# First-pair forget-gate broadcast moved on chip, with mixer-output splits and first residual tile rebalanced across engines

A Trainium2 kernel in raw Bass, reviewed for correctness before it was run.

## The reference

~~~python
import jax, jax.numpy as jnp
from jax import lax
import numpy as np
D_MODEL = 2048
BATCH = 1
SEQ = 512
DEPTH = 1
CHUNK = 64
D_MIX = D_MODEL
N_ATTN_HEADS = 16
HEAD_DIM = 64
D_ATTN = N_ATTN_HEADS * HEAD_DIM
D_RNN = D_MIX - D_ATTN
N_RNN_BLOCKS = 16
RNN_BLOCK = D_RNN // N_RNN_BLOCKS
RNN_CONV_W = 4
RG_C = 8.0
D_FF = 3 * D_MODEL
FFN_CONV_W = 3
Q_BLOCK = 128
EPS = 1e-6
D_IN = 3 * D_ATTN + N_ATTN_HEADS + 2 * D_RNN
SPLITS = (D_ATTN, 2 * D_ATTN, 3 * D_ATTN, 3 * D_ATTN + N_ATTN_HEADS, 3 * D_ATTN + N_ATTN_HEADS + D_RNN)
kernel_name = "fox_rglru_hymba_sandwich_block"
def rmsnorm(x, g):
    xf = x.astype(jnp.float32)
    y = xf * lax.rsqrt(jnp.mean(xf * xf, axis=-1, keepdims=True) + EPS)
    return (y * g.astype(jnp.float32)).astype(x.dtype)
def causal_dwconv(x, w, b):
    K = w.shape[0]
    S = x.shape[1]
    xp = jnp.pad(x, ((0, 0), (K - 1, 0), (0, 0)))
    return sum(xp[:, k:k + S] * w[k] for k in range(K)) + b
def forgetting_attention(q, k, v, log_f):
    S = q.shape[1]
    c = jnp.cumsum(log_f, axis=1).transpose(0, 2, 1)
    scale = HEAD_DIM ** -0.5
    outs = []
    for i in range(S // Q_BLOCK):
        q0 = i * Q_BLOCK
        kv_len = q0 + Q_BLOCK
        qb = q[:, q0:kv_len].astype(jnp.float32)
        kb = k[:, :kv_len].astype(jnp.float32)
        vb = v[:, :kv_len].astype(jnp.float32)
        logits = (jnp.einsum('bqhd,bkhd->bhqk', qb, kb) * scale
                  + c[:, :, q0:kv_len, None] - c[:, :, None, :kv_len])
        qpos = q0 + jnp.arange(Q_BLOCK)
        kpos = jnp.arange(kv_len)
        logits = jnp.where(kpos[None, :] <= qpos[:, None], logits, -jnp.inf)
        p = jax.nn.softmax(logits, axis=-1)
        outs.append(jnp.einsum('bhqk,bkhd->bqhd', p, vb).astype(v.dtype))
    return jnp.concatenate(outs, axis=1)
def rg_lru(x, w_a, b_a, w_x, b_x, lam):
    B, S, _ = x.shape
    xf = x.astype(jnp.float32)
    xb = xf.reshape(B, S, N_RNN_BLOCKS, RNN_BLOCK)
    r = jax.nn.sigmoid(jnp.einsum('bsni,nij->bsnj', xb, w_a.astype(jnp.float32)).reshape(B, S, D_RNN) + b_a)
    i_g = jax.nn.sigmoid(jnp.einsum('bsni,nij->bsnj', xb, w_x.astype(jnp.float32)).reshape(B, S, D_RNN) + b_x)
    log_a = -RG_C * r * jax.nn.softplus(-lam.astype(jnp.float32))
    a = jnp.exp(log_a)
    mult = jnp.sqrt(-jnp.expm1(2.0 * log_a))
    mult = jnp.where(jnp.arange(S)[None, :, None] == 0, 1.0, mult)
    bterm = mult * i_g * xf
    def combine(left, right):
        a1, b1 = left
        a2, b2 = right
        return a1 * a2, a2 * b1 + b2
    _, h = lax.associative_scan(combine, (a, bterm), axis=1)
    return h.astype(x.dtype)
def hybrid_mixer(h, w_in, b_forget, conv_rnn_w, conv_rnn_b, w_rg_a, b_rg_a, w_rg_x, b_rg_x,
                 rg_lambda, norm_attn_out, norm_rnn_out, w_out):
    B, S, _ = h.shape
    proj = h @ w_in
    q, k, v, f_logit, x_rnn, g_rnn = jnp.split(proj, SPLITS, axis=-1)
    q = q.reshape(B, S, N_ATTN_HEADS, HEAD_DIM)
    k = k.reshape(B, S, N_ATTN_HEADS, HEAD_DIM)
    v = v.reshape(B, S, N_ATTN_HEADS, HEAD_DIM)
    log_f = jax.nn.log_sigmoid((f_logit + b_forget).astype(jnp.float32))
    y_attn = forgetting_attention(q, k, v, log_f).reshape(B, S, D_ATTN)
    x_rnn = causal_dwconv(x_rnn, conv_rnn_w, conv_rnn_b)
    y_rnn = rg_lru(x_rnn, w_rg_a, b_rg_a, w_rg_x, b_rg_x, rg_lambda) * jax.nn.gelu(g_rnn)
    y = jnp.concatenate([rmsnorm(y_attn, norm_attn_out), rmsnorm(y_rnn, norm_rnn_out)], axis=-1)
    return y @ w_out
def conv_gated_mlp(h, w_gate, w_up, conv_ffn_w, conv_ffn_b, w_down):
    g = causal_dwconv(h @ w_gate, conv_ffn_w, conv_ffn_b)
    return (jax.nn.gelu(g) * (h @ w_up)) @ w_down
def setup_inputs(seed: int = 0) -> dict:
    key = jax.random.key(seed)
    ks = jax.random.split(key, 24)
    f32 = jnp.float32
    nrm = lambda k, shape, s: jax.random.normal(k, shape, f32) * s
    gain = lambda k, shape: 1.0 + 0.02 * jax.random.normal(k, shape, f32)
    L = DEPTH
    u = jax.random.uniform(ks[10], (L, D_RNN), f32, 0.9, 0.999)
    a0 = u ** (1.0 / RG_C)
    rg_lambda = jnp.log(a0) - jnp.log1p(-a0)
    return {
        "x": jax.random.normal(ks[0], (BATCH, SEQ, D_MODEL), f32),
        "norm_mix_pre": gain(ks[1], (L, D_MODEL)),
        "w_in": nrm(ks[2], (L, D_MODEL, D_IN), D_MODEL ** -0.5),
        "b_forget": 2.0 + 0.5 * jax.random.normal(ks[3], (L, N_ATTN_HEADS), f32),
        "conv_rnn_w": nrm(ks[4], (L, RNN_CONV_W, D_RNN), RNN_CONV_W ** -0.5),
        "conv_rnn_b": nrm(ks[5], (L, D_RNN), 0.01),
        "w_rg_a": nrm(ks[6], (L, N_RNN_BLOCKS, RNN_BLOCK, RNN_BLOCK), RNN_BLOCK ** -0.5),
        "b_rg_a": nrm(ks[7], (L, D_RNN), 0.01),
        "w_rg_x": nrm(ks[8], (L, N_RNN_BLOCKS, RNN_BLOCK, RNN_BLOCK), RNN_BLOCK ** -0.5),
        "b_rg_x": nrm(ks[9], (L, D_RNN), 0.01),
        "rg_lambda": rg_lambda,
        "norm_attn_out": gain(ks[11], (L, D_ATTN)),
        "norm_rnn_out": gain(ks[12], (L, D_RNN)),
        "w_out": nrm(ks[13], (L, D_MIX, D_MODEL), D_MIX ** -0.5),
        "norm_mix_post": gain(ks[14], (L, D_MODEL)),
        "norm_ffn_pre": gain(ks[15], (L, D_MODEL)),
        "w_gate": nrm(ks[16], (L, D_MODEL, D_FF), D_MODEL ** -0.5),
        "w_up": nrm(ks[17], (L, D_MODEL, D_FF), D_MODEL ** -0.5),
        "conv_ffn_w": nrm(ks[18], (L, FFN_CONV_W, D_FF), FFN_CONV_W ** -0.5),
        "conv_ffn_b": nrm(ks[19], (L, D_FF), 0.01),
        "w_down": nrm(ks[20], (L, D_FF, D_MODEL), D_FF ** -0.5),
        "norm_ffn_post": gain(ks[21], (L, D_MODEL)),
    }
def reference(x, norm_mix_pre, w_in, b_forget, conv_rnn_w, conv_rnn_b, w_rg_a, b_rg_a, w_rg_x,
              b_rg_x, rg_lambda, norm_attn_out, norm_rnn_out, w_out, norm_mix_post, norm_ffn_pre,
              w_gate, w_up, conv_ffn_w, conv_ffn_b, w_down, norm_ffn_post):
    for l in range(DEPTH):
        h = rmsnorm(x, norm_mix_pre[l])
        y = hybrid_mixer(h, w_in[l], b_forget[l], conv_rnn_w[l], conv_rnn_b[l], w_rg_a[l], b_rg_a[l],
                         w_rg_x[l], b_rg_x[l], rg_lambda[l], norm_attn_out[l], norm_rnn_out[l], w_out[l])
        x = x + rmsnorm(y, norm_mix_post[l])
        h = rmsnorm(x, norm_ffn_pre[l])
        y = conv_gated_mlp(h, w_gate[l], w_up[l], conv_ffn_w[l], conv_ffn_b[l], w_down[l])
        x = x + rmsnorm(y, norm_ffn_post[l])
    return x
_drawn_inputs = setup_inputs
def setup_inputs(seed=0):
    import zlib
    import numpy as np
    out = dict(_drawn_inputs(seed))
    spreads = {}
    factors = {'b_rg_a': 26.838,
     'b_rg_x': 8.0,
     'norm_attn_out': 16.333,
     'norm_rnn_out': 17.232,
     'norm_mix_post': 3.389,
     'norm_ffn_pre': 3.309,
     'conv_ffn_b': 22.862,
     'norm_ffn_post': 16.402}
    for name, (base, spread) in spreads.items():
        noise = np.random.default_rng([zlib.crc32(name.encode()), seed]).standard_normal(out[name].shape)
        drawn = base * np.exp(spread * noise) if base else spread * noise
        out[name] = __import__('jax').numpy.asarray(drawn.astype(out[name].dtype))
    for name, factor in factors.items():
        out[name] = (out[name] * factor).astype(out[name].dtype)
    return out
~~~

## The kernel before

This version passed the check below.

Parts that the change does not touch are left out, as marked.

~~~python
from contextlib import ExitStack
import concourse.bass as bass
from concourse import mybir
F32 = mybir.dt.float32
F32R = mybir.dt.float32r
ALU = mybir.AluOpType
ACT = mybir.ActivationFunctionType
AXX = mybir.AxisListType.X
P = 128
S = 512
D = 2048
KT = D // P
DA = 1024
NP = DA // P
HD = 64
RG_C = 8.0
FF = 3 * D
FT = FF // P
QT = S // P
UK = 8
UW = UK * P
EPS = 1e-6
SCALE = HD ** -0.5
NEG = -1e30
PER_PAIR = 10
U_MIX = 2
U_OUT = U_MIX + PER_PAIR * NP
U_FF = U_OUT + 2 * KT
U_DOWN = U_FF + 4 * FT
GROUPS = 4
PER_GROUP = FT // 2
NU = U_DOWN + GROUPS * PER_GROUP
COLS = {}
# ... lines 34 to 38 left out
    _n += _w
NPAR = _n
S_SEGS = [(3, 0, 0, 0), (2, 1, 0, 512), (0, 1, 384, 896), (1, 2, 0, 1024)]
S_COL = {q: c for q, _, _, c in S_SEGS}
T_SEGS = [(0, 0, 0, 0), (1, 1, 0, 512), (3, 1, 384, 896), (2, 2, 0, 1024)]
T_COL = {j: c for j, _, _, c in T_SEGS}
T_BANKS = [(0, 512), (512, 512), (1024, 256)]
CAUSAL = 1280
X_CHUNKS = ((0, 1), (1, 4), (4, 8), (8, 10), (10, 12), (12, 14), (14, KT))
Y_ORDER = (0, 8, 1, 2, 9, 3, 10, 4, 11, 5, 12, 6, 13, 14, 7, 15)
Y_POOL = (8, 9, 10, 11, 12, 13, 14)
Y_VECTOR = tuple(k for k in range(KT) if k not in Y_POOL)
AFTER_Y = KT + len(Y_VECTOR)
OUT_POOL = 5
LOG1P = [1.0 / n for n in (15, 13, 11, 9, 7, 5, 3)]
def word(t):
    return t.bitcast(F32)
def at_least(eng, sem, value):
    if isinstance(value, int) and value <= 0:
        return
    eng.wait_ge(sem, value)
class Chain:
    def __init__(self, eng, sem):
        self.eng, self.sem, self.base, self.n = eng, sem, 0, 0
    def __call__(self, instruction):
        self.n += 1
        instruction.then_inc(self.sem, 1)
        self.eng.wait_ge(self.sem, self.base + self.n)
    def loop(self, i, links):
        self.start, self.links = self.base + self.n, links
# ... lines 69 to 72 left out
def block_kernel(nc, xT, par_d, weights, gate_w, out):
    negc_d = nc.dram_tensor("negc", [2 * NP, S], F32, kind="Internal").ap()
    x1_d = nc.dram_tensor("x1_spill", [P, KT, S], F32, kind="Internal").ap()
    with ExitStack() as ctx:
        def sb_in(stack, name, shape, dt=F32):
            return stack.enter_context(nc.sbuf_tensor(name, [P, *shape], dt))
        def sb(name, shape, dt=F32):
            return sb_in(ctx, name, shape, dt)
        def sem(name):
            return ctx.enter_context(nc.semaphore(name))
# ... lines 83 to 94 left out
        banks = [ctx.enter_context(nc.psum_tensor(f"bank{i}", [P, S], F32)) for i in range(8)]
        PJ, SB, PT = banks[0:2], banks[2:5], banks[5:8]
        DOWN_BANKS = (banks[4:8], banks[0:4])
# ... lines 98 to 122 left out
        q_lo = sb_in(mix, "q_lo", [S], F32R)
        k_hi = sb_in(mix, "k_hi", [S], F32R)
        k_lo = sb_in(mix, "k_lo", [S], F32R)
        v_hi = sb_in(mix, "v_hi", [QT, P], F32R)
        v_lo = sb_in(mix, "v_lo", [QT, P], F32R)
        pt_hi = [sb_in(mix, f"pt_hi{e}", [CAUSAL], F32R) for e in range(2)]
        pt_lo = [sb_in(mix, f"pt_lo{e}", [CAUSAL], F32R) for e in range(2)]
        sm = sb_in(mix, "sm", [CAUSAL])
        negc = sb_in(mix, "negc_sb", [2, S])
        gw = sb_in(mix, "gw", [2, P])
        gw_hi = sb_in(mix, "gw_hi", [2, P], F32R)
        gw_lo = sb_in(mix, "gw_lo", [2, P], F32R)
        stats = sb_in(mix, "stats", [3, QT])
        lam4 = sb_in(mix, "lam4", [NP])
        lam8 = sb_in(mix, "lam8", [NP])
        lt = sb_in(mix, "lt", [6, NP])
        mask = sb_in(mix, "mask", [P])
        acc_b = sb_in(mix, "acc_b", [S])
        mix.close()
# ... lines 142 to 157 left out
        h_hi = (sb_in(ffn, "h_hi0", [2 * S], F32R), h_hi1)
        h_lo = (sb_in(ffn, "h_lo0", [2 * S], F32R), h_lo1)
        ffn.close()
        tail = ExitStack()
        yd_last = sb_in(tail, "yd_last", [4, S])
        sq_last = sb_in(tail, "sq_last", [4, S])
        tail.close()
        names = """par_landed hi_done split_done unit_used consts_set zeros_set
            act_hi_done act_split rnn_split sq_done sq_added sq_added_b sums_cleared sum_done std_done rms_set
            f_taken f_negabs f_exp negc_ready negc_stored negc_landed lam_negabs lam_exp lam_ready
            gw_landed gw_hi_done gw_split q_taken q_hi_done q_split k_taken k_hi_done k_split
            v_taken vt_done v_hi_done v_split x_taken xc_done xc_hi_done xc_split g_taken gel_done
            qk_done s_taken max_done exp_done probs_ready pt_done pt_hi_done pt_split pv_done ya_taken
            gates_done gates_taken gate_funcs yr_done ysq_done ynorm_ready y_scaled wo_taken o_done osq_done osum_ready
            res_landed og_scaled x1_done x1_stored x1_landed x1sq_done x1sum_ready x1sum_b_ready
            gate_taken conv_done gelu_done up_taken h_done h_hi_done h_split
            wd_taken wdsq_done wdsum_ready yd_last_done diag_done spread_done yd_scaled yd_scaled_b out_ready out_ready_b stored dve_chain""".split()
        (par_landed, hi_done, split_done, unit_used, consts_set, zeros_set,
         act_hi_done, act_split, rnn_split, sq_done, sq_added, sq_added_b, sums_cleared, sum_done, std_done, rms_set,
         f_taken, f_negabs, f_exp, negc_ready, negc_stored, negc_landed, lam_negabs, lam_exp, lam_ready,
         gw_landed, gw_hi_done, gw_split, q_taken, q_hi_done, q_split, k_taken, k_hi_done, k_split,
         v_taken, vt_done, v_hi_done, v_split, x_taken, xc_done, xc_hi_done, xc_split, g_taken, gel_done,
         qk_done, s_taken, max_done, exp_done, probs_ready, pt_done, pt_hi_done, pt_split, pv_done, ya_taken,
         gates_done, gates_taken, gate_funcs, yr_done, ysq_done, ynorm_ready, y_scaled, wo_taken, o_done, osq_done, osum_ready,
         res_landed, og_scaled, x1_done, x1_stored, x1_landed, x1sq_done, x1sum_ready, x1sum_b_ready,
         gate_taken, conv_done, gelu_done, up_taken, h_done, h_hi_done, h_split,
         wd_taken, wdsq_done, wdsum_ready, yd_last_done, diag_done, spread_done, yd_scaled, yd_scaled_b,
         out_ready, out_ready_b, stored, dve_chain) = [sem(n) for n in names]
        x_landed = [sem(f"x_landed{c}") for c in range(len(X_CHUNKS))]
# ... lines 187 to 222 left out
        def _(pool):
            pool.dma_start(gw[:], gate_w[0]).then_inc(gw_landed, 16)
            pool.memset(eps[:], EPS)
            pool.memset(ones[:], 1.0).then_inc(consts_set, 1)
            pool.memset(ident[:], 0.0).then_inc(zeros_set, 1)
            pool.memset(mask[:], 0.0).then_inc(zeros_set, 1)
            pool.memset(xr[:, 0:4], 0.0).then_inc(zeros_set, 1)
            pool.memset(acc[:], 0.0).then_inc(zeros_set, 1)
            pool.memset(acc_b[:], 0.0).then_inc(zeros_set, 1)
            pool.wait_ge(zeros_set, 5)
            pool.affine_select(out=ident[:], in_=ident[:], compare_op=ALU.not_equal, fill=1.0, base=0,
                               pattern=[[-1, P]], channel_multiplier=1).then_inc(consts_set, 1)
            pool.affine_select(out=mask[:], in_=mask[:], compare_op=ALU.is_ge, fill=NEG, base=0,
                               pattern=[[-1, P]], channel_multiplier=1).then_inc(consts_set, 1)
            for i in range(KT // 2):
                pool.wait_ge(sq_done, 2 * i + 2)
                at_least(pool, sq_added, i)
                pool.tensor_tensor(acc[:], acc[:], x_sb[:, 2 * i + 1], ALU.add).then_inc(sq_added, 1)
            pool.wait_ge(sum_done, 1)
            pool.memset(acc[:], 0.0).then_inc(sums_cleared, 1)
            pool.memset(acc_b[:], 0.0).then_inc(sums_cleared, 1)
            pool.wait_ge(negc_ready, 1)
            pool.dma_start(negc_d, tt[0:2 * NP]).then_inc(negc_stored, 16)
            pool.wait_ge(negc_stored, 16)
            pool.dma_start(negc[:], negc_d[0:2].partition_broadcast(P)).then_inc(negc_landed, 16)
            with pool.Fori(1, NP) as p:
                pool.wait_ge(gw_split, p)
                pool.dma_start(gw[:], gate_w[bass.ds(p, 1)].rearrange("a p m n -> p (a m) n")).then_inc(gw_landed, 16)
                pool.wait_ge(s_taken, p * 6)
                pool.dma_start(negc[:], negc_d[bass.ds(p * 2, 2)].partition_broadcast(P)).then_inc(negc_landed, 16)
            pool.wait_ge(ysq_done, 2 * (NP - 1))
            for k in Y_POOL:
                pool.tensor_scalar(y_t[:, k], y_t[:, k], col("g_y", k), None, ALU.mult).then_inc(y_scaled, 1)
            for k in Y_POOL:
                pool.wait_ge(act_hi_done, KT + Y_ORDER.index(k) + 1)
                pool.tensor_tensor(act_lo[:, k], y_t[:, k], word(act_hi[:, k]), ALU.subtract).then_inc(rnn_split, 1)
            pool.wait_ge(ynorm_ready, 2)
            pool.wait_ge(act_split, AFTER_Y)
            for k in range(KT):
                pool.wait_ge(unit_used, U_OUT + k)
                pool.dma_start(x1[:, k], xT[:, k]).then_inc(res_landed, 16)
            pool.wait_ge(rms_set, 4)
            with pool.Fori(0, KT) as k:
                pool.tensor_tensor(tile_of(og, k), tile_of(og, k), rms[:], ALU.mult).then_inc(og_scaled, 1)
            for k in range(1, KT // 2):
                pool.wait_ge(x1sq_done, k + 1)
                at_least(pool, x1sum_ready, k - 1)
                pool.tensor_tensor(acc[:], og[:, 0] if k == 1 else acc[:], og[:, k], ALU.add).then_inc(x1sum_ready, 1)
            pool.wait_ge(x1_stored, 16 * KT)
            for k in range(KT):
                pool.wait_ge(unit_used, U_DOWN + k)
                pool.dma_start(x1_back[:, k], x1_d[:, k]).then_inc(x1_landed, 16)
            pool.wait_ge(x1_landed, 16 * KT)
            pool.wait_ge(wdsum_ready, 1)
            pool.wait_ge(rms_set, 6)
            for k in range(OUT_POOL + 1):
                if k < OUT_POOL:
                    pool.tensor_tensor(yd[:, k], yd[:, k], rms[:], ALU.mult).then_inc(yd_scaled_b, 1)
                if k:
                    pool.wait_ge(yd_scaled_b, k)
# ... lines 283 to 285 left out
        def _(act):
            def split(u, s):
                act.wait_ge(raw_landed[s], (u - s) * 8 + 16)
                at_least(act, unit_used, u - 1)
                act.activation(w_hi[:, s], raw[:, s], ACT.Copy).then_inc(hi_done, 1)
            def split_h(n, s, ku):
                if s or not isinstance(n, int) or n:
                    act.wait_ge(unit_used, n + (U_DOWN - 1))
                act.activation(h_hi[s][:], two_tiles(h_t, ku), ACT.Copy).then_inc(h_hi_done, 1)
            def root(n, bank, dst, width=D):
                act.wait_ge(sum_done, n)
                act.activation(dst, bank[:], ACT.Sqrt, scale=1.0 / width, bias=eps[:, 0:1]).then_inc(std_done, 1)
            def column_roots(n, sums, spread):
# ... lines 299 to 301 left out
                act.wait_ge(spread_done, 1)
                act.activation(rms[:], spread[:], ACT.Copy).then_inc(rms_set, 1)
            def pt_his(n, e):
                for b, (c, w) in enumerate(T_BANKS):
                    act.wait_ge(pt_done, n * 3 + (b + 1))
                    act.activation(pt_hi[e][:, c:c + w], PT[b][:, 0:w], ACT.Copy).then_inc(pt_hi_done, 1)
            def exps(n):
                for i, (qt, _, _, c) in enumerate(S_SEGS):
# ... lines 310 to 317 left out
            def gate_functions(p):
                act.wait_ge(gates_taken, p * 2)
                act.activation(tt[:], rg[:], ACT.Tanh, scale=one_col(lam4, p - 1)).then_inc(gate_funcs, 1)
                act.activation(ae[:], rg[:], ACT.Exp, scale=one_col(lam8, p - 1)).then_inc(gate_funcs, 1)
                act.wait_ge(gate_funcs, p * 3 - 1)
                act.activation(st[:], tt[:], ACT.Sqrt).then_inc(gate_funcs, 1)
            def v_his(p):
                act.wait_ge(vt_done, p)
                act.activation(flat(v_hi), PJ[1][:], ACT.Copy).then_inc(v_hi_done, 1)
            def y_squares(p):
                act.wait_ge(ya_taken, p * 2)
# ... lines 329 to 331 left out
            def pair(p, prev):
# ... lines 333 to 348 left out
                if not prev:
                    split(u + 4, 0)
                    act.wait_ge(f_negabs, 1)
                    act.activation(w1[0:2 * NP], w1[0:2 * NP], ACT.Exp).then_inc(f_exp, 1)
                act.wait_ge(q_taken, p + 1)
                act.activation(q_hi[:], ev[:], ACT.Copy).then_inc(q_hi_done, 1)
                if prev:
                    split(u + 4, 0)
                split(u + 5, 1)
                if prev:
                    y_squares(p)
                act.wait_ge(k_taken, p + 1)
                act.activation(k_hi[:], ev[:], ACT.Copy).then_inc(k_hi_done, 1)
                act.wait_ge(gw_landed, p * 16 + 16)
                act.activation(gw_hi[:], gw[:], ACT.Copy).then_inc(gw_hi_done, 1)
                split(u + 6, 0)
                split(u + 7, 1)
                exps(p * 2)
                split(u + 8, 0)
                act.wait_ge(xc_done, p + 1)
                act.activation(xc_hi[:], xc[:], ACT.Copy).then_inc(xc_hi_done, 1)
                split(u + 9, 1)
                pt_his(p * 2, 0)
                exps(p * 2 + 1)
                split(u + 10, 0)
                act.wait_ge(g_taken, p + 1)
                act.activation(gel[:], ev[:], ACT.Gelu_apprx_tanh).then_inc(gel_done, 1)
            act.wait_ge(consts_set, 1)
            act.wait_ge(par_landed, 16)
            split(0, 0)
            for c, (k0, k1) in enumerate(X_CHUNKS):
                act.wait_ge(x_landed[c], 16)
                for k in range(k0, k1):
                    act.activation(act_hi[:, k], x_sb[:, k], ACT.Copy, scale=col("g_pre", k)).then_inc(act_hi_done, 1)
                    if k == UK - 2:
                        split(1, 1)
            def x_squares(k0, k1):
                for k in range(k0, k1):
                    act.wait_ge(act_split, k + 1)
                    act.activation(x_sb[:, k], x_sb[:, k], ACT.Square).then_inc(sq_done, 1)
            act.wait_ge(lam_negabs, 1)
            act.activation(lt[:, 1], lt[:, 0], ACT.Exp).then_inc(lam_exp, 1)
            split(2, 0)
            x_squares(0, 4)
            pair(0, False)
            act.wait_ge(lam_ready, 1)
            with act.Fori(1, NP) as p:
                pair(p, True)
            def y_hi(k):
                if k in Y_POOL:
                    act.wait_ge(y_scaled, Y_POOL.index(k) + 1)
                    act.activation(act_hi[:, k], y_t[:, k], ACT.Copy).then_inc(act_hi_done, 1)
                else:
                    act.activation(act_hi[:, k], y_t[:, k], ACT.Copy, scale=col("g_y", k)).then_inc(act_hi_done, 1)
            pt_his(2 * NP - 1, 1)
            v_his(NP)
            gates(NP)
            act.wait_ge(unit_used, U_OUT)
            for k in Y_ORDER[:5]:
                y_hi(k)
            gate_functions(NP)
            for k in Y_ORDER[5:14]:
                y_hi(k)
            act.wait_ge(ya_taken, 2 * NP)
            y_hi(NP - 1)
            split(U_OUT + 1, 1)
            act.wait_ge(yr_done, NP)
            y_hi(KT - 1)
            y_squares(NP)
            split(U_OUT + 2, 0)
            split(U_OUT + 3, 1)
# ... lines 420 to 433 left out
            with act.Fori(0, KT) as k:
                act.wait_ge(x1_done, k + 1)
                act.activation(tile_of(act_hi, k), tile_of(x1, k), ACT.Copy, scale=col("g_ffn", k)).then_inc(
                    act_hi_done, 1)
                act.activation(tile_of(og, k), tile_of(x1, k), ACT.Square).then_inc(x1sq_done, 1)
                act.dma_start(tile_of(x1_d, k), tile_of(x1, k)).then_inc(x1_stored, 16)
            def gelu_gate(j):
# ... lines 441 to 491 left out
        def _(dve):
# ... lines 493 to 504 left out
            def invert_root(n, dst, src):
                dve.wait_ge(std_done, n)
                dve.reciprocal(dst, src).then_inc(rms_set, 1)
                dve.wait_ge(rms_set, n)
            def invert_columns():
                dve.wait_ge(std_done, 4)
# ... lines 511 to 526 left out
            def lambda_terms():
                chain(dve.tensor_scalar(lt[:, 5], lam, -1.0, 0.0, ALU.mult, ALU.max))
                dve.wait_ge(lam_exp, 1)
                log1p_ratio(lt[:, 1], lt[:, 2], lt[:, 3])
                log1p_series(lt[:, 2], lt[:, 3], lt[:, 4])
                chain(dve.scalar_tensor_tensor(out=lt[:, 4], in0=lt[:, 4], scalar=2.0, in1=lt[:, 5], op0=ALU.mult,
                                               op1=ALU.add))
                dve.tensor_scalar(lam4[:], lt[:, 4], RG_C / 2, None, ALU.mult)
                dve.tensor_scalar(lam8[:], lt[:, 4], -RG_C, None, ALU.mult).then_inc(lam_ready, 1)
            H = 2 * NP
            def forget_logits():
                dve.tensor_tensor(v_t[0:H], PJ[0][0:H], rms[0:H], ALU.mult).then_inc(f_taken, 1)
                split(U_MIX + 4, 0)
                dve.wait_ge(f_taken, 1)
                chain(dve.tensor_scalar(v_t[0:H], v_t[0:H], par[0:H, COLS["b_forget"]:COLS["b_forget"] + 1], None,
                                        ALU.add))
                dve.scalar_tensor_tensor(out=w1[0:H], in0=v_t[0:H], scalar=-1.0, in1=v_t[0:H], op0=ALU.mult,
                                         op1=ALU.min).then_inc(f_negabs, 1)
            def forget_ratio():
                dve.wait_ge(f_exp, 1)
                log1p_ratio(w1[0:H], w2[0:H], rg[0:H])
            def forget_series():
                log1p_series(w2[0:H], rg[0:H], ig[0:H])
            def forget_sums():
                chain(dve.memset(st[0:H], 1.0))
                chain(dve.tensor_scalar(v_t[0:H], v_t[0:H], 0.0, None, ALU.min))
                chain(dve.scalar_tensor_tensor(out=v_t[0:H], in0=ig[0:H], scalar=-2.0, in1=v_t[0:H], op0=ALU.mult,
                                               op1=ALU.add))
                dve.tensor_tensor_scan(tt[0:H], st[0:H], v_t[0:H], 0.0, ALU.mult, ALU.subtract).then_inc(
                    negc_ready, 1)
            def pt_los(n, e):
                for b, (c, w) in enumerate(T_BANKS):
                    dve.wait_ge(pt_hi_done, n * 3 + (b + 1))
                    dve.tensor_tensor(pt_lo[e][:, c:c + w], PT[b][:, 0:w], word(pt_hi[e][:, c:c + w]),
                                      ALU.subtract).then_inc(pt_split, 1)
            def logits(n, e, p):
                if e == 0:
                    dve.wait_ge(negc_landed, p * 16 + 16)
                for i, (qt, b, bc, c) in enumerate(S_SEGS):
                    w = P * (qt + 1)
                    dve.wait_ge(qk_done, n * 3 + (b + 1))
                    ins = dve.scalar_tensor_tensor(out=sm[:, c:c + w], in0=SB[b][:, bc:bc + w], scalar=SCALE,
                                                   in1=negc[:, e, 0:w], op0=ALU.mult, op1=ALU.add)
                    if i == 1:
                        chain(ins)
                    else:
                        ins.then_inc(s_taken, 1)
                        dve.wait_ge(s_taken, n * 3 + (b + 1))
                    diag = sm[:, c + w - P:c + w]
                    chain(dve.tensor_tensor(diag, diag, mask[:], ALU.add))
                    dve.tensor_reduce(stats[:, 0, i:i + 1], sm[:, c:c + w], AXX, ALU.max, negate=True).then_inc(
                        max_done, 1)
            def probabilities(n):
# ... lines 580 to 585 left out
            def v_out(p):
                dve.wait_ge(unit_used, p * PER_PAIR + U_MIX)
                dve.tensor_tensor(v_t[:], PJ[0][:], rms[:], ALU.mult).then_inc(v_taken, 1)
            def v_los(p):
                dve.wait_ge(v_hi_done, p)
                dve.tensor_tensor(flat(v_lo), PJ[1][:], word(flat(v_hi)), ALU.subtract).then_inc(v_split, 1)
            def decay(p):
                dve.wait_ge(gate_funcs, p * 3 - 1)
# ... lines 594 to 611 left out
            def attention_out(p):
                for e in range(2):
                    dve.wait_ge(pv_done, p * 2 - 1 + e)
                    h = slice(HD * e, HD * e + HD)
                    dve.tensor_copy(tile_of(y_t, p - 1, h), PJ[e][h, :]).then_inc(ya_taken, 1)
            def add_squares(p, last=False):
                for e, a in enumerate((acc, acc_b)):
                    dve.wait_ge(ysq_done, p * 2 - 1 + e)
                    ins = dve.tensor_tensor(a[:], a[:], sq[:, e], ALU.add)
                    ins.then_inc(ynorm_ready, 1) if last else chain(ins)
            def pair(p, prev):
                u = p * PER_PAIR + U_MIX
# ... lines 624 to 636 left out
                if not prev:
                    invert_root(1, rms[:], std)
                    forget_logits()
                dve.wait_ge(unit_used, u + 2)
                dve.tensor_tensor(ev[:], SB[0][:], rms[:], ALU.mult).then_inc(q_taken, 1)
                if prev:
                    attention_out(p)
# ... lines 644 to 649 left out
                if not prev:
                    forget_ratio()
                dve.wait_ge(unit_used, u + 4)
                dve.tensor_tensor(ev[:], SB[1][:], rms[:], ALU.mult).then_inc(k_taken, 1)
                dve.wait_ge(k_hi_done, p + 1)
                dve.tensor_tensor(k_lo[:], ev[:], word(k_hi[:]), ALU.subtract).then_inc(k_split, 1)
                dve.wait_ge(gw_hi_done, p + 1)
                dve.tensor_tensor(gw_lo[:], gw[:], word(gw_hi[:]), ALU.subtract).then_inc(gw_split, 1)
                if prev:
                    add_squares(p)
                split(u + 6, 0)
                if not prev:
                    forget_series()
                    forget_sums()
                split(u + 7, 1)
                logits(p * 2, 0, p)
                probabilities(p * 2)
                split(u + 8, 0)
                dve.wait_ge(unit_used, u + 6)
                dve.tensor_tensor(xr[:, 4:], PJ[0][:], rms[:], ALU.mult).then_inc(x_taken, 1)
                dve.wait_ge(x_taken, p + 1)
                chain(dve.tensor_scalar(xc[:], xr[:, 4:4 + S], col("conv_w", p + 3 * NP), col("conv_b", p), ALU.mult,
                                        ALU.add))
                for tap in (2, 1, 0):
                    ins = dve.scalar_tensor_tensor(out=xc[:], in0=xr[:, 1 + tap:1 + tap + S],
                                                   scalar=col("conv_w", p + tap * NP), in1=xc[:], op0=ALU.mult,
                                                   op1=ALU.add)
                    chain(ins) if tap else ins.then_inc(xc_done, 1)
                dve.wait_ge(xc_hi_done, p + 1)
                dve.tensor_tensor(xc_lo[:], xc[:], word(xc_hi[:]), ALU.subtract).then_inc(xc_split, 1)
                if not prev:
                    lambda_terms()
                split(u + 9, 1)
                dve.wait_ge(unit_used, u + 8)
                dve.tensor_tensor(ev[:], PJ[1][:], rms[:], ALU.mult).then_inc(g_taken, 1)
                logits(p * 2 + 1, 1, p)
                pt_los(p * 2, 0)
# ... lines 687 to 689 left out
            dve.scalar_tensor_tensor(out=lt[:, 0], in0=lam, scalar=-1.0, in1=lam, op0=ALU.mult,
                                     op1=ALU.min).then_inc(lam_negabs, 1)
            split(0, 0)
            for k in range(KT):
                lo_of_scaled(k, x_sb, "g_pre", k)
                if k == UK - 2:
                    split(1, 1)
            def add_x_squares(k0, k1):
                for k in range(k0, k1, 2):
                    dve.wait_ge(sq_done, k + 1)
                    dve.tensor_tensor(acc_b[:], acc_b[:], x_sb[:, k], ALU.add).then_inc(sq_added_b, 1)
                    dve.wait_ge(sq_added_b, k // 2 + 1)
            split(2, 0)
            dve.wait_ge(zeros_set, 5)
            add_x_squares(0, 4)
            dve.wait_ge(consts_set, 3)
            pair(0, False)
            dve.wait_ge(sums_cleared, 2)
            with dve.Fori(1, NP) as p:
                chain.loop(p - 1, 5 + 5 + 2 + 5 + 1 + 3 + 5 + 1)
                pair(p, True)
                chain.end_loop(NP - 1)
            def y_lo(k):
                dve.wait_ge(act_hi_done, KT + Y_ORDER.index(k) + 1)
                dve.scalar_tensor_tensor(out=act_lo[:, k], in0=y_t[:, k], scalar=col("g_y", k), in1=word(act_hi[:, k]),
                                         op0=ALU.mult, op1=ALU.subtract).then_inc(act_split, 1)
            v_out(NP)
            pt_los(2 * NP - 1, 1)
            v_los(NP)
            for k in range(3):
                y_lo(k)
            decay(NP)
            for k in range(3, NP - 1):
                y_lo(k)
            attention_out(NP)
            y_lo(NP - 1)
            split(U_OUT + 1, 1)
            recurrence(NP)
            y_lo(KT - 1)
            add_squares(NP, True)
            split(U_OUT + 2, 0)
            split(U_OUT + 3, 1)
            invert_root(2, rms_a[:], rms_a[:])
            invert_root(3, rms_b[:], rms_b[:])
            chain(dve.memset(acc[:], 0.0))
            def out_tile(t, s, after_taken=None):
                first, second = ((SB[0], SB[1]), (PT[0], PT[1]))[s]
                dve.wait_ge(unit_used, t * 2 + (U_OUT + 2))
                chain(dve.tensor_tensor(o1[:], first[:], rms_a[:], ALU.mult))
                dve.tensor_tensor(o2[:], second[:], rms_b[:], ALU.mult).then_inc(wo_taken, 1)
# ... lines 740 to 746 left out
                ins = dve.tensor_tensor(acc[:], acc[:], sq[:, 0], ALU.add)
                ins.then_inc(osum_ready, 1) if isinstance(t, int) and t == KT - 1 else chain(ins)
            out_tile(0, 0, lambda: split(U_OUT + 4, 0))
            with dve.Fori(1, KT // 2) as i:
# ... lines 751 to 754 left out
                split(i * 4 + (U_OUT + 3), 1)
                out_tile(i * 2, 0)
                split(i * 4 + (U_OUT + 4), 0)
                chain.end_loop(KT // 2 - 1)
            out_tile(KT - 1, 1)
            split(U_FF + 1, 1)
            invert_columns()
            dve.wait_ge(res_landed, 16 * KT)
            def x1_tile(k):
                dve.wait_ge(og_scaled, k + 1)
                dve.tensor_tensor(tile_of(x1, k), tile_of(x1, k), tile_of(og, k), ALU.add).then_inc(x1_done, 1)
            x1_tile(0)
            with dve.Fori(1, KT) as k:
                x1_tile(k)
                dve.wait_ge(x1_done, k)
                lo_of_scaled(k - 1, x1, "g_ffn", k + (2 * KT - 1))
            dve.wait_ge(x1_done, KT)
            lo_of_scaled(KT - 1, x1, "g_ffn", 3 * KT - 1)
            def gate_tile(j, bank=PJ[0]):
                dve.wait_ge(unit_used, j * 4 + (U_FF + 2))
                dve.tensor_tensor(gb[:, 2:], bank[:], rms[:], ALU.mult).then_inc(gate_taken, 1)
                dve.wait_ge(gate_taken, j + 1)
                chain(dve.tensor_scalar(cv[:], gb[:, 2:2 + S], col("ffn_w", j + 2 * FT), col("ffn_b", j), ALU.mult,
# ... lines 778 to 780 left out
                dve.scalar_tensor_tensor(out=cv[:], in0=gb[:, 0:S], scalar=col("ffn_w", j), in1=cv[:],
                                         op0=ALU.mult, op1=ALU.add).then_inc(conv_done, 1)
            def up_tile(j, bank=PJ[1]):
                h = tile_of(h_t, j)
                dve.wait_ge(unit_used, j * 4 + (U_FF + 4))
                dve.tensor_tensor(h, bank[:], rms[:], ALU.mult).then_inc(up_taken, 1)
                dve.wait_ge(up_taken, j + 1)
                dve.wait_ge(gelu_done, j + 1)
                dve.tensor_tensor(h, h, cv[:], ALU.mult).then_inc(h_done, 1)
            split(U_FF + 2, 0)
            for k in range(KT // 2 + 1, KT):
# ... lines 792 to 794 left out
                ins = dve.tensor_tensor(rms_a[:], og[:, k - 1] if k == KT // 2 + 1 else rms_a[:], og[:, k], ALU.add)
                chain(ins) if k < KT - 1 else ins.then_inc(x1sum_b_ready, 1)
            split(U_FF + 4, 0)
            invert_root(5, rms[:], std)
# ... lines 799 to 822 left out
            def add_down_square(t):
                dve.wait_ge(wdsq_done, t + 1)
                src = sq_last[:, t - (KT - 4)] if t >= KT - 4 else sq[:, 0]
                ins = dve.tensor_tensor(acc[:], acc[:], src, ALU.add)
                ins.then_inc(wdsum_ready, 1) if t == KT - 1 else chain(ins)
            def down_tile(g, i):
                t = 4 * g + i
# ... lines 830 to 863 left out
        def _(pe):
# ... lines 865 to 891 left out
            def column_sum(bank, src):
                for j in range(QT):
                    last = pe.matmul(bank[:, j:j + 1], src[:, P * j:P * j + P], ones[:, 0:1], start=True, stop=True)
                last.then_inc(sum_done, 1)
            def spread(bank):
                pe.wait_ge(diag_done, 1)
                pe.matmul(bank[:], ones[:], sq[:, 0], start=True, stop=True).then_inc(spread_done, 1)
            def scores(n, e):
                h = slice(HD * e, HD * e + HD)
                for i, (qt, b, bc, _) in enumerate(S_SEGS):
# ... lines 902 to 905 left out
                    if i != 1:
                        last.then_inc(qk_done, 1)
            def transposes(n, e):
                pe.wait_ge(probs_ready, n + 1)
                at_least(pe, pt_split, n * 3)
                for i, (j, b, bc, _) in enumerate(T_SEGS):
# ... lines 912 to 915 left out
                    if i != 1:
                        last.then_inc(pt_done, 1)
            def values(n, e):
                pe.wait_ge(pt_split, n * 3 + 3)
                for j in range(QT):
                    w = P * (QT - j)
                    pt = slice(T_COL[j], T_COL[j] + w)
                    last = product(PJ[e][:, P * j:S], (v_hi[:, j], v_lo[:, j]), (pt_hi[e][:, pt], pt_lo[e][:, pt]),
                                   j == 0, j == QT - 1)
                last.then_inc(pv_done, 1)
            def v_transposes(p):
                pe.wait_ge(v_taken, p)
                pe.wait_ge(g_taken, p)
                for j in range(QT):
                    last = pe.transpose(PJ[1][:, P * j:P * j + P], v_t[:, P * j:P * j + P], ident[:])
                last.then_inc(vt_done, 1)
            def attention_rest(p):
                pe.wait_ge(v_split, p)
                values(p * 2 - 2, 0)
                values(p * 2 - 1, 1)
            def pair(p, prev):
# ... lines 937 to 951 left out
                    pe.wait_ge(ya_taken, p * 2 - 1)
                else:
                    pe.wait_ge(f_taken, 1)
                tile(u + 4, PJ[0])
                pe.wait_ge(q_split, p + 1)
                pe.wait_ge(k_split, p + 1)
                scores(p * 2, 0)
                if prev:
                    pe.wait_ge(ya_taken, p * 2)
                tile(u + 6, PJ[1])
                transposes(p * 2, 0)
                pe.wait_ge(s_taken, p * 6 + 3)
                scores(p * 2 + 1, 1)
                pe.wait_ge(x_taken, p + 1)
                tile(u + 8, PJ[0])
                pe.wait_ge(s_taken, p * 6 + 6)
                pe.wait_ge(gw_split, p + 1)
                pe.wait_ge(xc_split, p + 1)
                for g in range(2):
                    last = product(SB[1 + g][:], (gw_hi[:, g], gw_lo[:, g]), (xc_hi[:], xc_lo[:]), True, True)
                last.then_inc(gates_done, 1)
            def after_split(n):
                return lambda k: pe.wait_ge(act_split, n + k + 1)
            unit(0, 0, 0, PJ[0], True, False, after_split(0))
            unit(1, 1, 1, PJ[0], False, True, after_split(0))
            pe.wait_ge(consts_set, 3)
            pair(0, False)
            with pe.Fori(1, NP) as p:
                pair(p, True)
            transposes(2 * NP - 1, 1)
            v_transposes(NP)
            attention_rest(NP)
            def y_split(k):
                if k in Y_POOL:
                    pe.wait_ge(rnn_split, Y_POOL.index(k) + 1)
                else:
                    pe.wait_ge(act_split, KT + Y_VECTOR.index(k) + 1)
            def out_tile(t, s, first=False):
                u = t * 2 + U_OUT
# ... lines 991 to 1025 left out
            def down_unit(n, s, out_banks, start=False, stop=False):
                pe.wait_ge(split_done, n + (U_DOWN + 1))
                pe.wait_ge(h_split, n + 1)
                for kt in range(2):
                    tok = slice(S * kt, S * kt + S)
                    for i, bank in enumerate(out_banks):
                        last = product(bank[:], w_tile(s, 4 * kt + i), (h_hi[s][:, tok], h_lo[s][:, tok]),
                                       start and kt == 0, stop and kt == 1)
                last.then_inc(unit_used, 1)
            pe.wait_ge(std_done, 5)
            for g in range(GROUPS):
# ... lines 1037 to 1049 left out
def kernel(x, norm_mix_pre, w_in, b_forget, conv_rnn_w, conv_rnn_b, w_rg_a, b_rg_a, w_rg_x, b_rg_x, rg_lambda,
# ... lines 1051 to 1090 left out
    aps = [nc.dram_tensor(n, a.shape, F32, kind="ExternalInput").ap() for n, a in arrays.items()]
    out = nc.dram_tensor("out", (P, KT, S), F32, kind="ExternalOutput").ap()
# ... lines 1093 to 1097 left out
~~~

## The change

The first head pair no longer waits for a DRAM round trip to broadcast its cumulative forget row. TensorE multiplies a one-hot `pick` matrix by `tt[0:2 * NP]` into two PT banks, and ScalarE copies them into `negc`; later pairs still load from `negc_d`. More of the normalised-output tiles go to GpSimd, and ScalarE starts three of them before the last transposes. VectorE scales the first `og` tile itself, so the residual loop starts one GpSimd operation earlier.

~~~diff
--- before.py
+++ after.py
@@ -44,10 +44,10 @@
 T_COL = {j: c for j, _, _, c in T_SEGS}
 T_BANKS = [(0, 512), (512, 512), (1024, 256)]
 CAUSAL = 1280
 X_CHUNKS = ((0, 1), (1, 4), (4, 8), (8, 10), (10, 12), (12, 14), (14, KT))
-Y_ORDER = (0, 8, 1, 2, 9, 3, 10, 4, 11, 5, 12, 6, 13, 14, 7, 15)
-Y_POOL = (8, 9, 10, 11, 12, 13, 14)
+Y_ORDER = (0, 1, 2, 3, 4, 5, 6, 8, 9, 10, 11, 12, 13, 14, 7, 15)
+Y_POOL = (4, 5, 6, 8, 9, 10, 11, 12, 13, 14)
 Y_VECTOR = tuple(k for k in range(KT) if k not in Y_POOL)
 AFTER_Y = KT + len(Y_VECTOR)
 OUT_POOL = 5
 LOG1P = [1.0 / n for n in (15, 13, 11, 9, 7, 5, 3)]
@@ -128,8 +128,9 @@
         pt_hi = [sb_in(mix, f"pt_hi{e}", [CAUSAL], F32R) for e in range(2)]
         pt_lo = [sb_in(mix, f"pt_lo{e}", [CAUSAL], F32R) for e in range(2)]
         sm = sb_in(mix, "sm", [CAUSAL])
         negc = sb_in(mix, "negc_sb", [2, S])
+        pick = sb_in(mix, "pick", [2, P])
         gw = sb_in(mix, "gw", [2, P])
         gw_hi = sb_in(mix, "gw_hi", [2, P], F32R)
         gw_lo = sb_in(mix, "gw_lo", [2, P], F32R)
         stats = sb_in(mix, "stats", [3, QT])
@@ -163,9 +164,9 @@
         sq_last = sb_in(tail, "sq_last", [4, S])
         tail.close()
         names = """par_landed hi_done split_done unit_used consts_set zeros_set
             act_hi_done act_split rnn_split sq_done sq_added sq_added_b sums_cleared sum_done std_done rms_set
-            f_taken f_negabs f_exp negc_ready negc_stored negc_landed lam_negabs lam_exp lam_ready
+            f_taken f_negabs f_exp negc_ready negc_stored negc_spread negc_copied negc_landed lam_negabs lam_exp lam_ready
             gw_landed gw_hi_done gw_split q_taken q_hi_done q_split k_taken k_hi_done k_split
             v_taken vt_done v_hi_done v_split x_taken xc_done xc_hi_done xc_split g_taken gel_done
             qk_done s_taken max_done exp_done probs_ready pt_done pt_hi_done pt_split pv_done ya_taken
             gates_done gates_taken gate_funcs yr_done ysq_done ynorm_ready y_scaled wo_taken o_done osq_done osum_ready
@@ -173,9 +174,9 @@
             gate_taken conv_done gelu_done up_taken h_done h_hi_done h_split
             wd_taken wdsq_done wdsum_ready yd_last_done diag_done spread_done yd_scaled yd_scaled_b out_ready out_ready_b stored dve_chain""".split()
         (par_landed, hi_done, split_done, unit_used, consts_set, zeros_set,
          act_hi_done, act_split, rnn_split, sq_done, sq_added, sq_added_b, sums_cleared, sum_done, std_done, rms_set,
-         f_taken, f_negabs, f_exp, negc_ready, negc_stored, negc_landed, lam_negabs, lam_exp, lam_ready,
+         f_taken, f_negabs, f_exp, negc_ready, negc_stored, negc_spread, negc_copied, negc_landed, lam_negabs, lam_exp, lam_ready,
          gw_landed, gw_hi_done, gw_split, q_taken, q_hi_done, q_split, k_taken, k_hi_done, k_split,
          v_taken, vt_done, v_hi_done, v_split, x_taken, xc_done, xc_hi_done, xc_split, g_taken, gel_done,
          qk_done, s_taken, max_done, exp_done, probs_ready, pt_done, pt_hi_done, pt_split, pv_done, ya_taken,
          gates_done, gates_taken, gate_funcs, yr_done, ysq_done, ynorm_ready, y_scaled, wo_taken, o_done, osq_done, osum_ready,
@@ -228,11 +229,15 @@
             pool.memset(mask[:], 0.0).then_inc(zeros_set, 1)
             pool.memset(xr[:, 0:4], 0.0).then_inc(zeros_set, 1)
             pool.memset(acc[:], 0.0).then_inc(zeros_set, 1)
             pool.memset(acc_b[:], 0.0).then_inc(zeros_set, 1)
-            pool.wait_ge(zeros_set, 5)
+            pool.memset(pick[:], 0.0).then_inc(zeros_set, 1)
+            pool.wait_ge(zeros_set, 6)
             pool.affine_select(out=ident[:], in_=ident[:], compare_op=ALU.not_equal, fill=1.0, base=0,
                                pattern=[[-1, P]], channel_multiplier=1).then_inc(consts_set, 1)
+            for e in range(2):
+                pool.affine_select(out=pick[:, e], in_=pick[:, e], compare_op=ALU.not_equal, fill=1.0, base=-e,
+                                   pattern=[[0, P]], channel_multiplier=1).then_inc(consts_set, 1)
             pool.affine_select(out=mask[:], in_=mask[:], compare_op=ALU.is_ge, fill=NEG, base=0,
                                pattern=[[-1, P]], channel_multiplier=1).then_inc(consts_set, 1)
             for i in range(KT // 2):
                 pool.wait_ge(sq_done, 2 * i + 2)
@@ -243,9 +248,8 @@
             pool.memset(acc_b[:], 0.0).then_inc(sums_cleared, 1)
             pool.wait_ge(negc_ready, 1)
             pool.dma_start(negc_d, tt[0:2 * NP]).then_inc(negc_stored, 16)
             pool.wait_ge(negc_stored, 16)
-            pool.dma_start(negc[:], negc_d[0:2].partition_broadcast(P)).then_inc(negc_landed, 16)
             with pool.Fori(1, NP) as p:
                 pool.wait_ge(gw_split, p)
                 pool.dma_start(gw[:], gate_w[bass.ds(p, 1)].rearrange("a p m n -> p (a m) n")).then_inc(gw_landed, 16)
                 pool.wait_ge(s_taken, p * 6)
@@ -261,9 +265,9 @@
             for k in range(KT):
                 pool.wait_ge(unit_used, U_OUT + k)
                 pool.dma_start(x1[:, k], xT[:, k]).then_inc(res_landed, 16)
             pool.wait_ge(rms_set, 4)
-            with pool.Fori(0, KT) as k:
+            with pool.Fori(1, KT) as k:
                 pool.tensor_tensor(tile_of(og, k), tile_of(og, k), rms[:], ALU.mult).then_inc(og_scaled, 1)
             for k in range(1, KT // 2):
                 pool.wait_ge(x1sq_done, k + 1)
                 at_least(pool, x1sum_ready, k - 1)
@@ -362,8 +366,12 @@
                 act.wait_ge(gw_landed, p * 16 + 16)
                 act.activation(gw_hi[:], gw[:], ACT.Copy).then_inc(gw_hi_done, 1)
                 split(u + 6, 0)
                 split(u + 7, 1)
+                if not prev:
+                    act.wait_ge(negc_spread, 1)
+                    for e in range(2):
+                        act.activation(negc[:, e], PT[e][:], ACT.Copy).then_inc(negc_copied, 1)
                 exps(p * 2)
                 split(u + 8, 0)
                 act.wait_ge(xc_done, p + 1)
                 act.activation(xc_hi[:], xc[:], ACT.Copy).then_inc(xc_hi_done, 1)
@@ -399,16 +407,18 @@
                     act.wait_ge(y_scaled, Y_POOL.index(k) + 1)
                     act.activation(act_hi[:, k], y_t[:, k], ACT.Copy).then_inc(act_hi_done, 1)
                 else:
                     act.activation(act_hi[:, k], y_t[:, k], ACT.Copy, scale=col("g_y", k)).then_inc(act_hi_done, 1)
+            act.wait_ge(unit_used, U_OUT)
+            for k in Y_ORDER[:3]:
+                y_hi(k)
             pt_his(2 * NP - 1, 1)
             v_his(NP)
             gates(NP)
-            act.wait_ge(unit_used, U_OUT)
-            for k in Y_ORDER[:5]:
+            for k in Y_ORDER[3:8]:
                 y_hi(k)
             gate_functions(NP)
-            for k in Y_ORDER[5:14]:
+            for k in Y_ORDER[8:14]:
                 y_hi(k)
             act.wait_ge(ya_taken, 2 * NP)
             y_hi(NP - 1)
             split(U_OUT + 1, 1)
@@ -560,9 +570,12 @@
                     dve.tensor_tensor(pt_lo[e][:, c:c + w], PT[b][:, 0:w], word(pt_hi[e][:, c:c + w]),
                                       ALU.subtract).then_inc(pt_split, 1)
             def logits(n, e, p):
                 if e == 0:
-                    dve.wait_ge(negc_landed, p * 16 + 16)
+                    if isinstance(p, int):
+                        dve.wait_ge(negc_copied, 2)
+                    else:
+                        dve.wait_ge(negc_landed, p * 16)
                 for i, (qt, b, bc, c) in enumerate(S_SEGS):
                     w = P * (qt + 1)
                     dve.wait_ge(qk_done, n * 3 + (b + 1))
                     ins = dve.scalar_tensor_tensor(out=sm[:, c:c + w], in0=SB[b][:, bc:bc + w], scalar=SCALE,
@@ -659,10 +672,11 @@
                     add_squares(p)
                 split(u + 6, 0)
                 if not prev:
                     forget_series()
+                split(u + 7, 1)
+                if not prev:
                     forget_sums()
-                split(u + 7, 1)
                 logits(p * 2, 0, p)
                 probabilities(p * 2)
                 split(u + 8, 0)
                 dve.wait_ge(unit_used, u + 6)
@@ -701,9 +715,9 @@
                     dve.wait_ge(sq_added_b, k // 2 + 1)
             split(2, 0)
             dve.wait_ge(zeros_set, 5)
             add_x_squares(0, 4)
-            dve.wait_ge(consts_set, 3)
+            dve.wait_ge(consts_set, 5)
             pair(0, False)
             dve.wait_ge(sums_cleared, 2)
             with dve.Fori(1, NP) as p:
                 chain.loop(p - 1, 5 + 5 + 2 + 5 + 1 + 3 + 5 + 1)
@@ -715,13 +729,11 @@
                                          op0=ALU.mult, op1=ALU.subtract).then_inc(act_split, 1)
             v_out(NP)
             pt_los(2 * NP - 1, 1)
             v_los(NP)
-            for k in range(3):
+            for k in Y_VECTOR[:-2]:
                 y_lo(k)
             decay(NP)
-            for k in range(3, NP - 1):
-                y_lo(k)
             attention_out(NP)
             y_lo(NP - 1)
             split(U_OUT + 1, 1)
             recurrence(NP)
@@ -760,10 +772,12 @@
             split(U_FF + 1, 1)
             invert_columns()
             dve.wait_ge(res_landed, 16 * KT)
             def x1_tile(k):
-                dve.wait_ge(og_scaled, k + 1)
+                at_least(dve, og_scaled, k)
                 dve.tensor_tensor(tile_of(x1, k), tile_of(x1, k), tile_of(og, k), ALU.add).then_inc(x1_done, 1)
+            dve.wait_ge(rms_set, 4)
+            chain(dve.tensor_tensor(og[:, 0], og[:, 0], rms[:], ALU.mult))
             x1_tile(0)
             with dve.Fori(1, KT) as k:
                 x1_tile(k)
                 dve.wait_ge(x1_done, k)
@@ -957,9 +971,14 @@
                 pe.wait_ge(k_split, p + 1)
                 scores(p * 2, 0)
                 if prev:
                     pe.wait_ge(ya_taken, p * 2)
-                tile(u + 6, PJ[1])
+                def spread_negc():
+                    pe.wait_ge(negc_ready, 1)
+                    for e in range(2):
+                        last = pe.matmul(PT[e][:], pick[0:2 * NP, e], tt[0:2 * NP], start=True, stop=True)
+                    last.then_inc(negc_spread, 1)
+                tile(u + 6, PJ[1], middle2=None if prev else spread_negc)
                 transposes(p * 2, 0)
                 pe.wait_ge(s_taken, p * 6 + 3)
                 scores(p * 2 + 1, 1)
                 pe.wait_ge(x_taken, p + 1)
@@ -973,9 +992,9 @@
             def after_split(n):
                 return lambda k: pe.wait_ge(act_split, n + k + 1)
             unit(0, 0, 0, PJ[0], True, False, after_split(0))
             unit(1, 1, 1, PJ[0], False, True, after_split(0))
-            pe.wait_ge(consts_set, 3)
+            pe.wait_ge(consts_set, 5)
             pair(0, False)
             with pe.Fori(1, NP) as p:
                 pair(p, True)
             transposes(2 * NP - 1, 1)
~~~

## The check

The check is the build for the chip, then a run in the instruction-level simulator with its race detector on. The run must end, and the outputs must be finite and agree with the reference within bounds. The ways it can end:

A. it passes
B. a data race: two accesses to the same memory (SBUF, PSUM or DRAM) that nothing orders, a PSUM bank conflict among them
C. a semaphore race: a wait that different increments can meet, or an increment or clear that is not ordered with a wait and can change what the wait sees
D. deadlock or hang: instructions wait on each other for ever, whether the build finds the cycle, the simulator stops, or the run times out
E. NaN or inf turns up in an output or on the way
F. wrong values: finite, but they differ from the reference by more than the check allows
G. a read of memory that was never written or still holds another tile's data, or an access out of bounds
H. the build refuses the kernel: no space, an operand or instruction that the hardware rules do not allow, or a check of the builder such as low-precision accumulation
I. the chip stops the program with an error

## The review, before the run

**Least trusted: `tt` after the first pair.** `forget_sums` writes `tt[0:H]` and raises `negc_ready`. Two readers follow.
- TensorE reads `tt` in `spread_negc`. ScalarE waits on `negc_spread`, so its later writes are ordered after this read.
- The DMA `pool.dma_start(negc_d, tt[0:2 * NP])` also reads it. Its completion, `negc_stored`, is waited on only by GpSimd.

The next writer is ScalarE in `gate_functions(1)`: `act.activation(tt[:], rg[:], ACT.Tanh, ...)`. It covers all partitions, so it overwrites the DMA's source.

Before the change, GpSimd waited on `negc_stored`, issued the broadcast, and VectorE's `logits(0, 0, 0)` waited for `negc_landed` 16. Everything in pair 1 therefore followed the store. Now `logits` in pair 0 waits on `negc_copied`, which says nothing about the store.

The first outgoing edges left from GpSimd around `negc_stored` are these:
- The p=1 `gw` DMA raises `gw_landed` to 32. ScalarE waits for that only after `k_taken` in pair 1. The visible rest of `pair` from `if not prev: split(u + 4, 0)` holds no `gate_functions` call, so that call lies in the omitted head, before this wait.
- `negc_landed` 16 is consumed by `logits(2, 0, 1)`, later still.
- `sums_cleared` is raised before the store is issued, so it does not help.

The inputs of `gate_functions(1)` are `gates_taken` 2 and `gates_done` 1, fed by `s_taken` 6, `gw_split` 1 and `xc_split` 1. None of these passes through `negc_stored`. The DMA page of the Trainium skill makes the completion semaphore the only ordering for a transfer, and no chain leads from it to this write. In practice the store should finish long before, so values would be right, but the two accesses are unordered.

**PT banks.** ScalarE copies PT[0] and PT[1] after `negc_spread`, raised by the last matmul. `transposes(0, 0)` overwrites them after `probs_ready` 1, which follows VectorE's `negc_copied` 2 wait. The PJ[1] accumulation is in another bank. Safe.

**`negc`.** Pair 0 reads after two ScalarE copies. The p=1 DMA waits for `s_taken` 6. The loop waits for `p * 16`, and p=1 is the first DMA, so counts match.

**Deadlock in pair 0.** `split(u + 7, 1)` is unit 9 and needs `unit_used` 8, reached at the end of `tile(u + 4)`. It precedes `forget_sums`, so TensorE inside `tile(u + 6)` gets `negc_ready`; ScalarE has done both splits before waiting on `negc_spread`. No cycle.

**Constants.** `zeros_set` has six increments; VectorE's wait for 5 still covers `acc_b`. `consts_set` totals 5 (ones, ident, two picks, mask), matching both new waits. `base=-e` with channel multiplier 1 puts ones on partition e, so the product is row e of `tt`.

**Output splits.** `Y_VECTOR` is (0, 1, 2, 3, 7, 15) and `AFTER_Y` is 22. VectorE issues `y_lo` in that order and GpSimd follows `Y_POOL`, matching `y_split`. `ysq_done` 14 covers the squares of tiles 0–6 and 8–14 before in-place scaling. Later `x1` loads into 4–6 wait for `unit_used` U_OUT+4, after the first output tile consumed all splits.

**Earlier `unit_used` U_OUT wait.** This is 82, reached by `tile(80)` in pair 7, before `transposes(15, 1)`. It needs nothing from ScalarE's tail, so it cannot block.

**`og`.** GpSimd raises `og_scaled` 15 times; `x1_tile(k)` waits for k, and tile 0 is ordered by `chain` after `rms_set` 4. Safe.

**Unseen.** `pick` adds 1 KiB per partition and shifts later mix buffers; the full budget and the overlays are not visible. The `middle2` argument of `tile` is also out of sight.

Numerics: one-hot fp32 products add only zeros.

Chances: A 17%, B 69%, C 2%, D 3%, E 1%, F 2%, G 2%, H 4%, I 0%.

Forecast: B.

## The result

The version failed with a data race.

~~~text
RaceCondition: Single-core race (core 0)
WRITE(tt) without proper synchronization with prior op READ(tt) that updates negc_stored to 16, but this WRITE only waited on negc_stored >= 0. The prior op is SDMA packets on SWDGE queue 0 (qPoolDynamic) engines 0,1,2,3,4,5,6,7,8,9,10,11,12,13,14,15 (#1 on engine 0).
Prior Instruction I-155 :  PL DMACopy wait:S[negc_ready]>=1 out=[dt.float32@negc_set:[[512, 16], [1, 512]]] in=[dt.float32@tt_set:[[512, 16], [1, 512]]] queue=qPoolDynamic mode=Copy oob_is_err=True cce_op=AluOpType.bypass single_packet=False ant_dge_precooked=False  update:S[negc_stored]+=16
Current Instruction I-538 : ACT Activation out=[dt.float32@tt_set:[[512, 128], [1, 512]]] in=[dt.float32@rg_set:[[512, 128], [1, 512]], 0, dt.float32@lam4_set:R[Activation_tmp_536][[8, 128], [1, 1]], 0] func=ActivationFunctionType.Tanh  update:S[gate_funcs]++1
~~~

## The repair

A later version passed the same check. Against the failing version:

~~~diff
--- before.py
+++ after.py
@@ -394,18 +394,19 @@
                 for k in range(k0, k1):
                     act.wait_ge(act_split, k + 1)
                     act.activation(x_sb[:, k], x_sb[:, k], ACT.Square).then_inc(sq_done, 1)
             act.wait_ge(lam_negabs, 1)
             act.activation(lt[:, 1], lt[:, 0], ACT.Exp).then_inc(lam_exp, 1)
             split(2, 0)
             x_squares(0, 4)
             pair(0, False)
             act.wait_ge(lam_ready, 1)
+            act.wait_ge(negc_stored, 16)
             with act.Fori(1, NP) as p:
                 pair(p, True)
             def y_hi(k):
                 if k in Y_POOL:
                     act.wait_ge(y_scaled, Y_POOL.index(k) + 1)
                     act.activation(act_hi[:, k], y_t[:, k], ACT.Copy).then_inc(act_hi_done, 1)
                 else:
                     act.activation(act_hi[:, k], y_t[:, k], ACT.Copy, scale=col("g_y", k)).then_inc(act_hi_done, 1)
             act.wait_ge(unit_used, U_OUT)
~~~

## Why

**The fault.** `tt` has two readers after `forget_sums` raises `negc_ready`. TensorE reads it in `spread_negc`, and the GpSimd-queue DMA `pool.dma_start(negc_d, tt[0:2 * NP]).then_inc(negc_stored, 16)` reads its first 16 partitions. The next writer that the tool names is ScalarE's `act.activation(tt[:], rg[:], ACT.Tanh, ...)` in `gate_functions`, which covers all 128 partitions and so overlaps the DMA's source.

Before the change a chain ordered the two without ScalarE waiting on `negc_stored` in any printed line:
- GpSimd waited for `negc_stored` 16, then issued `pool.dma_start(negc[:], negc_d[0:2].partition_broadcast(P))`.
- That raised `negc_landed` to 16, which VectorE awaited in the first `logits` call (`p * 16 + 16` with p = 0).
- The first pair's later results, and so its gate functions, which ScalarE runs in the loop's first trip, depended on those logits.

The change deletes this broadcast, and in pair 0 VectorE now waits with `dve.wait_ge(negc_copied, 2)`. That semaphore follows `negc_spread`, which proves only that TensorE has read `tt`. The store became a side branch whose completion is awaited by GpSimd alone.

**Why the message appears.** The prior op I-155 is the store, waiting on `negc_ready` and adding 16 to `negc_stored`. I-538 is the Tanh. Its scale is indexed by a register, `R[Activation_tmp_536]`, so it belongs to the `act.Fori(1, NP)` body and not to the tail call `gate_functions(NP)`. "only waited on negc_stored >= 0" means that nothing ScalarE had waited for implied the store's completion.

The message gives no trip. The counts point to the first, p = 1. GpSimd's p = 1 `gw` load is issued after its `negc_stored` wait and raises `gw_landed` from 16 to 32. ScalarE awaits 32 in trip p = 1, at `act.wait_ge(gw_landed, p * 16 + 16)`, so later trips are ordered behind the store. The call of `gate_functions` in `pair` is not printed; its absence from the visible rest of `pair` places it before that wait.

**The repair.** One added line, `act.wait_ge(negc_stored, 16)`, stands between `pair(0, False)` and the loop. `negc_stored` is raised once, by 16, so the wait holds until the whole store is complete, and ScalarE's queue then places every loop Tanh after it. This is a cure: it adds the missing edge between the DMA's read and the write. It cannot wait for ever: the store needs `negc_ready`, which VectorE raises in pair 0, and GpSimd's earlier waits depend on nothing in ScalarE's loop. The repaired version passed.

**What has nothing to do with it.** The repair leaves the `pick` matrices, `spread_negc`, the PT copies, `consts_set` at 5, the new `Y_ORDER` and `Y_POOL`, `at_least(dve, og_scaled, k)` and the `split`/`forget_sums` swap as they were, and that version passes.

**Not settled.** Whether the store had in fact finished before the Tanh in the simulated run is not shown. How far the outputs of the failing version agree with the reference is not shown either.

## On a chip

It could do harm: if the store were still reading when the Tanh ran, `negc_d` could take tanh values in place of cumulative forget sums, and later pairs could load wrong `negc` rows with no error. That nothing but the completion semaphore orders the two rests on the code and on the Trainium skill's page "DMA: Bandwidth & Descriptors". How likely the overlap is on a chip is not run; the code places much of the first pair's work between the two.

## The review in hindsight

The forecast was right, and the message names the pair of accesses the review put first. The deciding step was to list both readers of `tt` and then to follow the first edges leaving GpSimd around `negc_stored`: `gw_landed` 32 and `negc_landed` 16 come too late, `sums_cleared` too early. The review then checked the inputs of the Tanh (`s_taken` 6, `gw_split` 1, `xc_split` 1) and found that none passes through the store.

It also saw what the removed broadcast had been doing beyond delivering data: "Everything in pair 1 therefore followed the store."

One sentence goes further than the evidence: "In practice the store should finish long before, so values would be right". No timing was shown for it. It did not sway the choice, because the review went on to say that the accesses were unordered.

## What to carry to other kernels

When a DMA or a wait is removed from a critical path, list everything it ordered besides the data it carried. A DMA that stays in the code but leaves that path may still be reading its source until its completion semaphore is full, so find the next writer of that source and trace a chain from the completion to it. When the next writer is another engine, a wait by the issuing engine alone does not order that writer: look for something issued after that wait which the writer waits for, directly or through other engines, before its write. In a loop, check the first trip separately, since an edge that protects later trips may come too late in that one.
